# A change to a kernel

A Trainium2 kernel in raw Bass. Each change is traced through the code before it is run; then its result is given, and at the end why.

## The inputs

From the reference program:

~~~python
D_MODEL = 1024
BATCH = 1
SEQ = 256
DEPTH = 1
DEC_BATCH = 8
DEC_SEQ = 1
PAST_LEN = 2048
PAGE_SIZE = 128
N_META = 16
RET_HEADS = 4
RET_DK = 128
RET_DV = 256
RET_QK = RET_HEADS * RET_DK
RET_V = RET_HEADS * RET_DV
CHUNK = 128
LEAD_PAD = (-N_META) % CHUNK
ROPE_BASE = 10000.0
POOL_WINDOWS = (2, 4, 8, 16)
POOL_GROUPS = 4
POOL_GROUP_DIM = D_MODEL // 8
POOL_WIDTH = POOL_GROUPS * POOL_GROUP_DIM
POOL_BUF = max(POOL_WINDOWS) - 1
N_EXPERTS = 32
TOP_K = 4
D_FF = D_MODEL
SWIGLU_LIMIT = 7.0
SWIGLU_ALPHA = 1.702
MOE_BLOCK = 128
EPS = 1e-6
IN_WIDTHS = (RET_QK, RET_QK, RET_V, RET_V, POOL_WIDTH, D_MODEL, D_MODEL)
IN_TOTAL = sum(IN_WIDTHS)
IN_SPLITS = tuple(int(s) for s in np.cumsum(IN_WIDTHS)[:-1])
kernel_name = "gated_retention_pool_moe_step"
_drawn_inputs = setup_inputs
def setup_inputs(seed: int = 0) -> dict:
    key = jax.random.key(seed)
    ks = jax.random.split(key, 24)
    f32 = jnp.float32
    nrm = lambda k, shape, s: jax.random.normal(k, shape, f32) * s
    return {
        "x_prompt": nrm(ks[0], (BATCH, SEQ, D_MODEL), 1.0),
        "x_sample": nrm(ks[1], (DEC_BATCH, DEC_SEQ, D_MODEL), 1.0),
        "state_ret": nrm(ks[2], (DEPTH, DEC_BATCH, RET_HEADS, RET_DK, RET_DV), 0.5),
        "state_pool": nrm(ks[3], (DEPTH, DEC_BATCH, POOL_BUF, POOL_WIDTH), 1.0),
        "meta_tokens": nrm(ks[4], (N_META, D_MODEL), 1.0),
        "norm_mix": 1.0 + nrm(ks[5], (DEPTH, D_MODEL), 0.05),
        "w_in": nrm(ks[6], (DEPTH, D_MODEL, IN_TOTAL), D_MODEL ** -0.5),
        "ret_gn": 1.0 + nrm(ks[7], (DEPTH, RET_V), 0.05),
        "pool_w": nrm(ks[8], (DEPTH, POOL_GROUPS, POOL_GROUP_DIM, POOL_GROUP_DIM), POOL_GROUP_DIM ** -0.5),
        "pool_scale": 1.0 + nrm(ks[9], (DEPTH, POOL_WIDTH), 0.05),
        "w_ret_branch": nrm(ks[10], (DEPTH, RET_V, D_MODEL), RET_V ** -0.5),
        "w_pool_branch": nrm(ks[11], (DEPTH, POOL_WIDTH, D_MODEL), POOL_WIDTH ** -0.5),
        "w_out": nrm(ks[12], (DEPTH, D_MODEL, D_MODEL), D_MODEL ** -0.5),
        "norm_ffn": 1.0 + nrm(ks[13], (DEPTH, D_MODEL), 0.05),
        "w_router": nrm(ks[14], (DEPTH, D_MODEL, N_EXPERTS), D_MODEL ** -0.5),
        "b_router": nrm(ks[15], (DEPTH, N_EXPERTS), 0.01),
        "w_gate_up": nrm(ks[16], (DEPTH, N_EXPERTS, D_MODEL, 2 * D_FF), D_MODEL ** -0.5),
        "b_gate_up": nrm(ks[17], (DEPTH, N_EXPERTS, 2 * D_FF), 0.02),
        "w_down": nrm(ks[18], (DEPTH, N_EXPERTS, D_FF, D_MODEL), D_FF ** -0.5),
        "b_down": nrm(ks[19], (DEPTH, N_EXPERTS, D_MODEL), 0.02),
        "norm_final": 1.0 + nrm(ks[20], (D_MODEL,), 0.05),
    }
def setup_inputs(seed=0):
    import zlib
    import numpy as np
    out = dict(_drawn_inputs(seed))
    spreads = {}
    factors = {'b_gate_up': 5.648, 'b_down': 6.54}
    for name, (base, spread) in spreads.items():
        noise = np.random.default_rng([zlib.crc32(name.encode()), seed]).standard_normal(out[name].shape)
        drawn = base * np.exp(spread * noise) if base else spread * noise
        out[name] = __import__('jax').numpy.asarray(drawn.astype(out[name].dtype))
    for name, factor in factors.items():
        out[name] = (out[name] * factor).astype(out[name].dtype)
    return out
~~~

## The kernel

This version passes the check below. Parts that the changes do not touch are left out, as marked.

~~~python
from contextlib import ExitStack
import numpy as np
import concourse.bass as bass
from concourse import mybir
F32 = mybir.dt.float32
F32R = mybir.dt.float32r
I32 = mybir.dt.int32
U32 = mybir.dt.uint32
ALU = mybir.AluOpType
ACT = mybir.ActivationFunctionType
AX = mybir.AxisListType
P = 128
D = 1024
KD = D // P
WARM = 6
NPR, NS, NM = 256, 8, 16
NT = NPR + NS
NA = NT + NM
H, DK, DV = 4, 128, 256
PG = 4
WINDOWS = (2, 4, 8, 16)
PBUF = 15
NE = 32
TOPK = 4
CAP = 64
NPASS = -(-NT // CAP)
NPAIR = NE // 2
ALPHA, LIMIT = 1.702, 7.0
EPS = 1e-6
PAST = 2048
FAR = 4096.0
UNIT = 2048
SLOT = 2 * UNIT
RING = 8
RING_EARLY = 6
KC = KD // 2
HEAD = [(0, "gu", k) for k in range(KC)] + [(1, "gu", k) for k in range(KC)]
DOWN = [(0, "dn", q) for q in range(KC)]
BODY = [(0, "gu", k) for k in range(KC)] + DOWN + [(1, "gu", k) for k in range(KC)]
LAST = HEAD + DOWN + [(1, "dn", q) for q in range(KC)]
PASS = len(HEAD) + (NPAIR - 2) * len(BODY) + len(LAST)
assert PASS % RING == 0 and 2 * len(BODY) % RING == 0 and NPAIR % 2 == 0
BIAS_AT = 9
ADDS = KD * (NPAIR - 1)
GATHERS = NPAIR + 1
V0, K0, Q0, P0, G0, GA0, GB0 = 0, 8, 12, 16, 20, 28, 36
PROJ = [*range(8, 16), *range(4, 8), *range(0, 4), *range(24, 28), *range(16, 24), *range(28, 36), *range(36, 44)]
N_IN = len(PROJ)
T_POOL, T_YB, T_YA, T_OUT, T_END = 44, 48, 56, 64, 72
AUX_BANKS = {}
AUX_AFTER = {n: [] for n in range(-1, T_END)}
def _aux(after, name, banks):
    AUX_BANKS[name] = banks
    AUX_AFTER[after].append(name)
# ... lines 55 to 73 left out
AUX = [a for n in range(-1, T_END) for a in AUX_AFTER[n]]
AUX_AT = {a: i for i, a in enumerate(AUX)}
def bank_owner(i):
    last = 0
    for j in range(i):
        if set(AUX_BANKS[AUX[j]]) & set(AUX_BANKS[AUX[i]]):
            last = j + 1
    return last
CHUNKS = ([("in", n) for n in range(0, N_IN, 2)] + [("pb", c) for c in range(2)]
          + [("ret", c) for c in range(4)] + [("out", c) for c in range(4)])
MIX_SLOTS = 4
C_PB = N_IN // 2
C_RET, C_OUT = C_PB + 2, C_PB + 6
def last_tile(i):
    kind, c = CHUNKS[i]
    return {"in": c + 1, "pb": T_YB + 4 * c + 3, "ret": T_YA + 2 * c + 1, "out": T_OUT + 2 * c + 1}[kind]
ROOT_AFTER = {21: 0, 23: 1, 34: 2}
CONST = {}
# ... lines 92 to 97 left out
N_CONST = _o + (-_o) % 4
EARLY = CONST["before"][0]
N_KEPT = CONST["cos"][0]
def constants():
    c = np.zeros((P, N_CONST), np.float32)
    def put(name, v):
        o, w = CONST[name]
        c[:, o:o + w] = v
# ... lines 106 to 129 left out
    put("fold", np.tile(np.eye(NE), (P // NE, 1)))
    put("eps", EPS)
    return c
def log_decay():
    return np.log1p(-np.exp2(np.float32(-5.0) - np.arange(H, dtype=np.float32))).astype(np.float32)
CHUNK_DEC = [float(np.exp(np.float32(P) * g)) for g in log_decay()]
STEP_DEC = [float(np.exp(g)) for g in log_decay()]
def build(nc, ins, outs):
# ... lines 138 to 140 left out
    with ExitStack() as ctx:
        def sem(name):
            return ctx.enter_context(nc.semaphore(name))
        mixer_only = ExitStack()
        def sb(name, n, dt=F32, where=ctx):
            return where.enter_context(nc.sbuf_tensor(name, [P, n], dt))
        def msb(name, n):
            return sb(name, n, F32, mixer_only)
        ring = sb("ring", RING_EARLY * SLOT)
        def slot(s):
            if s < RING_EARLY:
                return ring[:, s * SLOT:(s + 1) * SLOT]
            return late_ring[:, (s - RING_EARLY) * SLOT:(s - RING_EARLY + 1) * SLOT]
        def unit(u):
            return ring[:, u * UNIT:(u + 1) * UNIT]
        early = [4 * UNIT]
        def in_ring(n):
            o = early[0]
            early[0] += n
            assert early[0] <= 8 * UNIT
            return ring[:, o:o + n]
# ... lines 162 to 172 left out
        def const(name):
            o, w = CONST[name]
            return consts[:, o:o + w] if o < N_KEPT else mix_consts[:, o - N_KEPT:o - N_KEPT + w]
# ... lines 176 to 182 left out
        small = sb("small", 136)
        stats = small[:, 0:24].rearrange("p (h s) -> p h s", h=H)
        moments = small[:, 24:32].rearrange("p (h s) -> p h s", h=H)
        spread = small[:, 32:36]
        sumsq, rms, rstd = small[:, 40:44], small[:, 44:47], small[:, 48:51]
        top = small[:, 56:80].rearrange("p (t j) -> p t j", t=3)
        neg_top = small[:, 80:83]
# ... lines 190 to 192 left out
        passes_f = small[0:1, 104:105]
        y_sums, y_sum = small[:, 112:118], small[:, 118:121]
        ffn_pairs = small[:, 128:136]
        top_i = sb("top_i", 24, U32).rearrange("p (t j) -> p t j", t=3)
# ... lines 197 to 202 left out
        vk = msb("vk", 2 * D + 2 * H * DK + DV + 2 * DK)
        mix_consts = msb("mix_consts", N_CONST - N_KEPT)
        p_ext_all = msb("p_ext", PG * (NM + NPR))
        win_all = msb("win", 2 * (NM + NPR))
        assert KD * NA + vk.shape[1] + N_CONST - N_KEPT + PG * (NM + NPR) + 2 * (NM + NPR) >= (RING - RING_EARLY) * SLOT
        x_kept = msb("x_kept", KD * NA).rearrange("p (k t) -> p k t", k=KD)
        qk = msb("qk", H * NT + H * NA)
        q_T = qk[:, 0:H * NT].rearrange("p (h t) -> p h t", h=H)
        k_T = qk[:, H * NT:].rearrange("p (h t) -> p h t", h=H)
        gate_a = qk[:, 0:KD * NT].rearrange("p (k t) -> p k t", k=KD)
        tok = vk[:, 0:3 * D].rearrange("p (t d) -> p t d", t=3)
        v_tok = vk[:, 0:2 * D].rearrange("p (t v) -> p t v", t=2)
        k_tok = vk[:, 2 * D:2 * D + 2 * H * DK].rearrange("p (t d) -> p t d", t=2)
        small_rows = vk[:, 2 * D + 2 * H * DK:]
        v_few, k_few, k_meta = small_rows[:, 0:DV], small_rows[:, DV:DV + DK], small_rows[:, DV + DK:]
        o_s = normed[:, 2, 0:DV]
        gate_b = vk[:, 0:KD * NT].rearrange("p (k t) -> p k t", k=KD)
        p_ext = p_ext_all.rearrange("p (g t) -> p g t", g=PG)
        win = win_all.rearrange("p (s t) -> p s t", s=2)
        rstd_row = win_all[:, 0:NA]
        pooled = msb("pooled", PG * NT).rearrange("p (g t) -> p g t", g=PG)
        rs = msb("rs", 2 * H * DV)
        rows = rs[:, 0:D]
        ret_s = rs.rearrange("p (s h v) -> p s h v", s=2, h=H)
        sc = msb("sc", 2 * H * P)
        scores = sc.rearrange("p (c h i) -> p c h i", c=2, h=H)
        qd_all = msb("qd", 2 * H * P)
        qd = qd_all.rearrange("p (c h i) -> p c h i", c=2, h=H)
        match = qd_all[:, 0:3 * TOPK * NE].rearrange("p (t j e) -> p t j e", t=3, j=TOPK)
        pool_w = msb("pool_w", PG * P).rearrange("p (g e) -> p g e", g=PG)
        w_router = msb("w_router", KD * NE).rearrange("p (k e) -> p k e", k=KD)
        b_router = msb("b_router", NE)
        logit_parts = msb("logit_parts", NT)
        squares = qk[:, D:2 * D]
        squares_last, squares_sum = (sc[:, a:a + 3 * P] for a in (0, 3 * P))
        both_squares = sc[:, 0:6 * P]
        mixer_only.close()
        late_ring = sb("late_ring", (RING - RING_EARLY) * SLOT)
        x_T = sb("x_T", KD * P).rearrange("p (k j c) -> p k j c", k=KD, j=2)
        act_T = sb("act_T", 2 * KD * CAP).rearrange("p (j k c) -> p j k c", j=2, k=KD)
        h_raw = sb("h_raw", 2 * D).rearrange("p (j f) -> p j f", j=2)
        hg, hu, hs = (sb(n, KD * CAP).rearrange("p (m c) -> p m c", m=KD) for n in ("hg", "hu", "hs"))
        out_hi, out_lo = sb("out_hi", D, F32R), sb("out_lo", D, F32R)
        one_hot, pair_hot, gated = (sb(n, 3 * P).rearrange("p (t j c) -> p t j c", t=3, j=2)
                                    for n in ("one_hot", "pair_hot", "gated"))
        w_final = sb("w_final", D)
        b_dn = sb("b_dn", D)
        g_T = sb("g_T", NT)
        g_b = sb("g_b", NT)
        hot_T, hot_last = (sb(n, NT, F32R) for n in ("hot_T", "hot_last"))
        slot_gates = sb("slot_gates", 4)
        slot_gate, slot_gate_last = (slot_gates[:, i:i + 1] for i in range(2))
        out_sq = sb("out_sq", D)[:, :]
        y_squares = (h_raw[:, 0], h_raw[:, 1], out_sq)
        y_rows = y_squares
        act_last = out_sq.rearrange("p (j k c) -> p j k c", j=2, k=KD)
        psum = ctx.enter_context(nc.psum_tensor("psum", [P, 8, 512], F32))
        def banks(a, n=1):
            return psum[:, a:a + n].rearrange("p b c -> p (b c)")
        def y_tok(t):
            return banks((0, 2, 6)[t], 2)
        Y_HALVES = [(n, t) for n in range(2) for t in (0, 1, 2)]
        x_in = [sem(f"x_in{t}") for t in range(3)]
        ident_in, consts_in, rows_in, hist_in, misc_in, final_in = (
            sem(n) for n in ("ident_in", "consts_in", "rows_in", "hist_in", "misc_in", "final_in"))
        wmix_in = [sem(f"wmix_in{s}") for s in range(MIX_SLOTS)]
        state_in = [sem(f"state_in{s}") for s in range(4)]
# ... lines 270 to 283 left out
        y_squared, y_turned, xn_ready, router_ready, totals_done = (
            sem(n) for n in ("y_squared", "y_turned", "xn_ready", "router_ready", "totals_done"))
        squares_summed, sq_few = sem("squares_summed"), sem("sq_few")
        parts_done, parts_took = sem("parts_done"), sem("parts_took")
        logits_done, neg_ready, exp_ready, chosen_ready, placed, passes_ready, place_ready = (
# ... lines 289 to 306 left out
        ffn_in, b_gu_in, gates_ready = (sem(n) for n in ("ffn_in", "b_gu_in", "gates_ready"))
        y_full, y_sq, y_summed, y_weighted, y_rms, y_rstd, y_ready, y_s_ready = (
            sem(n) for n in ("y_full", "y_sq", "y_summed", "y_weighted", "y_rms", "y_rstd", "y_ready", "y_s_ready"))
        class Steps:
            def __init__(self, eng, s):
                self.eng, self.s, self.n, self.base = eng, s, 0, 0
            def __call__(self, ins):
                self.n += 1
                ins.then_inc(self.s, 1)
                return ins
            def wait(self):
                self.eng.wait_ge(self.s, self.n + self.base)
        def wait_taken(eng, n):
            if n < T_YB:
                eng.wait_ge(act_took, n + 1)
            else:
                eng.wait_ge(dve_took, n - T_YB + 1)
        TILES = ((0, P), (P, P), (2 * P, NS))
        gu_w = ins["w_gate_up"].rearrange("l e (k p i) f -> (l e) p k (i f)", p=P, i=2)
        dn_w = ins["w_down"].rearrange("l e (k p i) f -> (l e) p k (i f)", p=P, i=4)
        def chunk_slot(chunks, c, b=0):
            return (c if chunks is HEAD else len(HEAD) + b * len(BODY) + c) % RING
        def chunk_number(r, chunks, p, c):
            if chunks is HEAD:
                return PASS * r + c
            return PASS * r + len(BODY) * (p - 1) + len(HEAD) + c
        def chunk_there(r, chunks, p, c, b=0):
            before = c if chunks is HEAD else len(HEAD) + b * len(BODY) + c
            whole = 16 * (PASS // RING) * r + 16 * (before // RING + 1)
            if chunks is HEAD:
                return whole
            return whole + 16 * len(BODY) // RING * (p - b - 1)
# ... lines 339 to 360 left out
        def _(sp):
# ... lines 362 to 365 left out
            for t in range(2):
                sp.dma_start(tok[:, t, :], x_prompt[0, t * P:(t + 1) * P, :]).then_inc(x_in[t], 16)
            sp.wait_ge(cleared, 2)
            sp.dma_start(tok[0:NS, 2, :], x_sample.rearrange("b s d -> (b s) d")).then_inc(x_in[2], 16)
            sp.dma_start(tok[NS:NS + NM, 2, :], meta).then_inc(x_in[2], 16)
            def mix_chunk(i):
                kind, c = CHUNKS[i]
# ... lines 373 to 408 left out
            def stream(r, chunks, p, b=0):
                for c in range(len(chunks)):
                    if chunks is LAST and chunks[c][1] == "dn" and chunks[c][2] % 2 == 0:
                        continue
                    sp.wait_ge(used, chunk_number(r, chunks, p, c) - RING + 1)
                    load_chunk(sp, chunks, p, c, b)
# ... lines 415 to 438 left out
        def _(pool):
            step = Steps(pool, pool_step)
            nc.gpsimd.memset(small[:, 0:4], 1.0).then_inc(cleared, 1)
            nc.gpsimd.memset(y_sums, 0.0).then_inc(zeroed, 1)
            nc.gpsimd.memset(tok[:, 2, :], 0.0).then_inc(cleared, 1)
            nc.gpsimd.memset(place[:, :, :], FAR).then_inc(zeroed, 1)
            nc.gpsimd.memset(k_few[:, :], 0.0).then_inc(few_cleared, 1)
# ... lines 446 to 458 left out
            def only_k(b):
                if b >= 2:
                    pool.wait_ge(aux_done, AUX_AT[("outer", b - 2)] + 1)
                nc.gpsimd.tensor_scalar(k_only[:, b % 2], k_few, const("of_row")[:, b:b + 1], None,
                                        ALU.mult).then_inc(k_only_ready, 1)
# ... lines 464 to 469 left out
            for g, w in enumerate(WINDOWS):
                pool.wait_ge(act_took, P0 + g + 1)
                src, lag = p_ext[:, g], 1
                for i in range(g + 1):
                    dst = win[:, i % 2]
                    step(nc.gpsimd.tensor_tensor(dst[:, 2 * lag - 1:n], src[:, 2 * lag - 1:n],
                                                 src[:, lag - 1:n - lag], ALU.add))
                    step.wait()
                    src, lag = dst, 2 * lag
                step(nc.gpsimd.tensor_scalar(src[:, NM:n], src[:, NM:n], 1.0 / w, None, ALU.mult))
                pool.wait_ge(aux_took, AUX_AT[("hist",)] + 1)
                step(nc.gpsimd.tensor_tensor(hist_sum[:, g], hist_sum[:, g], p_s[:, g], ALU.add))
                step.wait()
                step(nc.gpsimd.tensor_scalar(hist_sum[:, g], hist_sum[:, g], 1.0 / w, None, ALU.mult))
                step(nc.gpsimd.tensor_tensor(pooled[:, g, 0:NPR], src[:, NM:n], p_ext[:, g, NM:n], ALU.subtract))
                step.wait()
                nc.gpsimd.tensor_tensor(pooled[:, g, NPR:NT], hist_sum[:, g], p_s[:, g],
                                        ALU.subtract).then_inc(pooled_ready, 1)
# ... lines 488 to 518 left out
        def _(pe):
# ... lines 520 to 594 left out
            def read_state(b):
                pe.wait_ge(aux_took, AUX_AT[("outer", b)] + 1)
                for h in range(H):
                    last = mm(psum[32 * h:32 * h + 32, 3, 0:DV], q_only[:, h, b], state_s[:, b % 4, h], start=b == 0,
                              stop=b == NS - 1)
                last.then_inc(outer_read, 1)
            def add_parts(blocks):
                pe.wait_ge(dve_took, T_OUT + blocks[-1] - T_YB + 1)
                for d in blocks:
                    g = d % 4
                    last = mm(psum[NE * g:NE * (g + 1), 7, 0:NT], w_router[:, d], y_T[:, d], start=d < 4,
                              stop=d >= 3)
                return last
            def fold_parts():
                pe.wait_ge(parts_took, 1)
                for t in (0, 2, 1):
                    c0, n = TILES[t]
                    mm(psum[0:n, 3, t * NE:(t + 1) * NE], logit_parts[:, c0:c0 + n], const("fold"), start=t == 0, stop=False)
            def add_last_logits():
                d = KD - 1
                pe.wait_ge(dve_took, T_OUT + d - T_YB + 1)
                for t in (0, 2, 1):
                    c0, n = TILES[t]
                    last = mm(psum[0:n, 3, t * NE:(t + 1) * NE], y_T[:, d, c0:c0 + n], w_router[:, d], start=False,
                              stop=False)
                last.then_inc(logits_done, 1)
            def add_squares(of, final):
                for t in range(3):
                    last = mm(psum[:, 3, 3 * NE + t:3 * NE + t + 1], of[:, t * P:(t + 1) * P], ones[:, 0:1], start=False,
                              stop=final and t == 2)
                return last
# ... lines 626 to 707 left out
            def keep_busy(bank, n):
                for i in range(n):
                    mm(psum[:, bank, 0:NT], ident, y_T[:, i], start=True, stop=True)
# ... lines 711 to 718 left out
            def count_tokens():
                for t in range(3):
                    last = mm(psum[:, 3, 0:NE], ones, chosen[:, t], start=t == 0, stop=t == 2)
                last.then_inc(totals_done, 1)
# ... lines 723 to 745 left out
            def down_rows(slots, hidden, h, i, n):
                for j in range(2):
                    w = slot(slots[j])[:, i * D + n * 512:i * D + (n + 1) * 512]
                    last = mm(psum[j * CAP:(j + 1) * CAP, 4 + n], hidden[:, j, 4 * h + i], w, start=h == 0 and i == 0,
                              stop=h == 1 and i == 3)
                if h == 1 and i == 3 and n == 0:
                    last.then_inc(down_half, 1)
                return last
            def down_there(r, chunks, p, c, b=0):
                slots = [chunk_slot(chunks, c + j, b) for j in range(2)]
                for j in range(2):
                    pe.wait_ge(expert_in[slots[j]], chunk_there(r, chunks, p, c + j, b))
                return slots
            def use_down(r, chunks, p, c, b=0):
                slots = down_there(r, chunks, p, c, b)
                h = chunks[c][2] // 2
                order = [(i, n) for n in range(2) for i in range(4)] if h else [(i, n) for i in range(4)
                                                                              for n in range(2)]
                for i, n in order:
                    last = down_rows(slots, act_T, h, i, n)
                last.then_inc(used, 2)
# ... lines 767 to 789 left out
            def hold_clock(r):
                pe.wait_ge(zeros_ready, r + 1)
                mm(psum[:, 0], one_hot[:, 0].rearrange("p j c -> p (j c)"), consts[:, 0:512], start=False, stop=False)
            def turn_hidden(r, p, j):
                for m in range(KD):
                    if m % 4 == 0:
                        pe.wait_ge(raw_ready, 2 * NE * r + 4 * p + 2 * j + 1 + m // 4)
                    f0 = m // 4 * 4 * P + m % 4
                    last = pe.transpose(psum[:, 6 + m // 4, (m % 4) * P:(m % 4 + 1) * P],
                                        h_raw[:, j, f0:f0 - m % 4 + 4 * P:4], ident)
                last.then_inc(hidden_turned, 1)
            def gather(r, g, half, bank, part=None):
                blocks = range(4 * half, 4 * half + 4) if part is None else range(4 * half + 2 * part, 4 * half + 2 * part + 2)
                if half == 0 and part != 1:
                    pe.wait_ge(one_hot_ready, GATHERS * r + g + 1)
                for k in blocks:
                    d0 = k // 2 * 2 * P + k % 2
                    for t in range(3):
                        last = mm(psum[:, bank + half, (k % 4) * P:(k % 4 + 1) * P],
                                  normed[:, t, d0:d0 - k % 2 + 2 * P:2],
                                  one_hot[:, t].rearrange("p j c -> p (j c)"), start=t == 0, stop=t == 2)
                if part != 0:
                    last.then_inc(gathered, 1)
            def turn_gates(r):
                pe.wait_ge(gates_ready, r + 1)
                for t, (c0, n) in enumerate(TILES):
                    last = pe.transpose(psum[0:NE, 3, c0:c0 + n], gates[0:n, t], ident[0:n, 0:n])
                last.then_inc(gates_turned, 1)
            def turn_gated(r, p, bank):
                pe.wait_ge(gated_ready, NPAIR * r + p + 1)
                for t in range(3):
                    last = pe.transpose(psum[:, bank, t * P:(t + 1) * P], gated[:, t].rearrange("p j c -> p (j c)"), ident)
                last.then_inc(gated_turned, 1)
            def scatter(r, s, tiles, bias=False):
                for d in tiles:
                    if d >= 2:
                        pe.wait_ge(y_added, ADDS * r + KD * s + d)
                    o, c = psum[:, 6 + d % 2, 0:NT], slice(d * P, (d + 1) * P)
                    if bias:
                        mm(o, b_dn[0:NE, c], g_b[0:NE, :], start=True, stop=True).then_inc(scattered, 1)
                    else:
                        mm(o, out_hi[:, c], hot_T[:, :], start=True, stop=False)
                        mm(o, out_lo[:, c], hot_T[:, :], start=False, stop=True).then_inc(scattered, 1)
            def turn_y(t):
                c0, n = TILES[t]
                for d in range(KD):
                    mm(y_tok(t)[0:n, d * P:(d + 1) * P], y_T[:, d, c0:c0 + n], ident, start=d % 4 == 0, stop=False,
                       is_transpose=True)
            def top_up(n, t, hot, final):
                c0, rows_n = TILES[t]
                o, c = y_tok(t)[0:rows_n, n * 512:(n + 1) * 512], slice(n * 512, (n + 1) * 512)
                mm(o, hot[:, c0:c0 + rows_n], out_hi[:, c], start=False, stop=False)
                return mm(o, hot[:, c0:c0 + rows_n], out_lo[:, c], start=False, stop=final)
            def y_back(past):
                pe.wait_ge(y_kept, 3 * past + 3)
                for d in range(KD):
                    if d >= 2:
                        pe.wait_ge(y_restored, KD * past + d - 1)
                    for t, (c0, n) in enumerate(TILES):
                        last = pe.transpose(psum[:, 4 + d % 2, c0:c0 + n], y_rows[t][0:n, d * P:(d + 1) * P], ident[0:n, 0:n])
                    last.then_inc(y_returned, 1)
            def load_passes():
                pe.wait_ge(passes_ready, 1)
                return pe.value_load(passes_i[0:1, 0:1], min_val=1, max_val=NPASS)
# ... lines 854 to 955 left out
            def finish(passes):
                for n, t in Y_HALVES:
                    if t == 0:
                        pe.wait_ge(out_split, 2 * NPAIR * passes + n)
                    top_up(n, t, hot_last, True).then_inc(y_full, 1)
            passes = one_pass(0)
            with pe.If(passes < 2):
# ... lines 963 to 976 left out
        def _(act_e):
            step = Steps(act_e, act_step)
            A = nc.scalar.activation
# ... lines 980 to 984 left out
            for t in range(2):
                act_e.wait_ge(x_in[t], 16)
                A(squares, tok[:, t], ACT.Square, accum_out=sumsq[:, t:t + 1]).then_inc(sq_done, 1)
                act_e.wait_ge(sq_done, t + 1)
            act_e.wait_ge(sq_few, 1)
            act_e.wait_ge(ident_in, 16)
            A(rms, sumsq[:, 0:3], ACT.Sqrt, bias=const("eps")[:, 0:1], scale=1.0 / D).then_inc(rms_done, 1)
            for k in range(KD):
                act_e.wait_ge(x_turned, k + 1)
                nc.scalar.copy(x_kept[:, k], psum[:, k, 0:NA]).then_inc(kept, 1)
            for n in range(T_YB):
# ... lines 996 to 1028 left out
                if n in ROOT_AFTER:
                    i = ROOT_AFTER[n]
                    heads = 1 if i == 2 else H
                    act_e.wait_ge(spread_ready, i + 1)
                    A(spread[:, 0:heads], moments[:, 0:heads, 1], ACT.Sqrt, bias=const("eps")[:, 0:1]).then_inc(
                        spread_rooted, 1)
            A(small[:, 1:2], small[:, 0:1], ACT.Sqrt)
# ... lines 1036 to 1044 left out
            def exponents():
                act_e.wait_ge(neg_ready, 1)
                for t, (_, n) in enumerate(TILES):
                    A(expd[0:n, t], logits[0:n, t], ACT.Exp, bias=neg_top[0:n, t:t + 1]).then_inc(exp_ready, 1)
                A(sumsq[0:1, 0:1], sumsq[0:1, 0:1], ACT.Silu).then_inc(out_split, 1)
            def take_hidden(r, p, j, last):
                act_e.wait_ge(half_done, NE * r + 2 * p + j + 1)
                nc.scalar.copy(h_raw[:, j, 0:512], psum[:, 2 * j]).then_inc(raw_ready, 1)
                act_e.wait_ge(used, last + 1)
                nc.scalar.copy(h_raw[:, j, 512:D], psum[:, 2 * j + 1]).then_inc(raw_ready, 1)
            def silu(r, p, j):
                act_e.wait_ge(gate_clipped, NE * r + 2 * p + j + 1)
                A(hs[:, :, :], hg[:, :, :], ACT.Silu, scale=ALPHA).then_inc(silu_ready, 1)
            def take_gates(r, p, bank, gate):
                act_e.wait_ge(gated_turned, NPAIR * r + p + 1)
                A(g_T[:, :], psum[:, bank, 0:NT], ACT.Copy, accum_out=gate).then_inc(g_T_ready, 1)
            def take_down(r, p, last, gate):
                act_e.wait_ge(down_half, NPAIR * r + p + 1)
                act_e.wait_ge(g_T_ready, NPAIR * r + p + 1)
                A(out_hi[:, 0:512], psum[:, 4], ACT.Copy, scale=gate).then_inc(out_ready, 1)
                act_e.wait_ge(used, last + 1)
                A(out_hi[:, 512:D], psum[:, 5], ACT.Copy, scale=gate).then_inc(out_ready, 1)
            def load_passes():
                act_e.wait_ge(passes_ready, 1)
                return act_e.value_load(passes_i[0:1, 0:1], min_val=1, max_val=NPASS)
# ... lines 1070 to 1098 left out
            def finish(passes):
                for i, (n, t) in enumerate(Y_HALVES):
                    rows_n = TILES[t][1]
                    c = slice(n * 512, (n + 1) * 512)
                    act_e.wait_ge(y_full, i + 1)
                    A(y_squares[t][0:rows_n, c], y_tok(t)[0:rows_n, c], ACT.Square,
                      accum_out=y_sums[0:rows_n, 3 * n + t:3 * n + t + 1]).then_inc(y_sq, 1)
                act_e.wait_ge(y_summed, 1)
                A(rms, y_sum, ACT.Sqrt, bias=const("eps")[:, 0:1], scale=1.0 / D).then_inc(y_rms, 1)
                act_e.wait_ge(y_weighted, 6)
                act_e.wait_ge(y_rstd, 1)
# ... lines 1110 to 1125 left out
        def _(dve):
            V = nc.vector
            step = Steps(dve, dve_step)
            def aux(a):
# ... lines 1130 to 1150 left out
                elif kind == "hist":
                    for g, w in enumerate(WINDOWS):
                        rows_g = ps[:, g * P:g * P + NS * PBUF].rearrange("p (b t) -> p b t", b=NS)
                        last = V.tensor_reduce(hist_sum[:, g], rows_g[:, :, PBUF - w + 1:], AX.X, ALU.add)
                elif kind == "s_meta":
                    last = V.tensor_copy(ret_s[:, 0], psum[:, bank:bank + H, 0:DV])
# ... lines 1157 to 1161 left out
                elif kind == "s_next":
                    c = a[1]
                    for h in range(H):
                        last = V.scalar_tensor_tensor(ret_s[:, 1 - c, h], ret_s[:, c, h], CHUNK_DEC[h],
                                                      banks(bank, 2)[:, h * DV:(h + 1) * DV], ALU.mult, ALU.add)
                elif kind == "o":
                    last = group_norm(a[1], banks(bank, 2), H)
# ... lines 1169 to 1171 left out
                elif kind == "outer":
                    b = a[1]
                    dve.wait_ge(state_in[b % 4], 16 * (b // 4 + 1))
                    for h in range(H):
                        last = V.scalar_tensor_tensor(state_s[:, b % 4, h], state_s[:, b % 4, h], STEP_DEC[h],
                                                      psum[:, bank + h, 0:DV], ALU.mult, ALU.add)
                elif kind == "z_s":
                    dve.wait_ge(act_took, GA0)
                    z_s = z_T[:, :, NPR:NT].rearrange("p (h v) b -> p h v b", v=2)
                    step(V.tensor_tensor(z_s, z_s, ps[:, 0:2 * P].rearrange("p (v h c) -> p h v c", v=2, h=H)[
                        :, :, :, 0:NS], ALU.mult))
                    step.wait()
                    last = V.tensor_tensor(z_T[:, :, NPR:NT], z_T[:, :, NPR:NT], gn_w.rearrange(
                        "p (k b) -> p k b", b=1).broadcast_to([P, KD, NS]), ALU.mult)
                elif kind == "z":
                    j = a[1]
                    last = V.scalar_tensor_tensor(z_T[:, j, 0:NPR], ps[:, 0:NPR], gn_w[:, j:j + 1], z_T[:, j, 0:NPR],
                                                  ALU.mult, ALU.mult)
                last.then_inc(aux_took, 1)
            def group_norm(i, ps, heads):
                for h in range(heads):
                    step(V.bn_stats(stats[:, h], ps[:, h * DV:(h + 1) * DV]))
                step.wait()
                for h in range(heads):
                    last = V.bn_aggr(moments[:, h], stats[:, h])
                last.then_inc(spread_ready, 1)
                dve.wait_ge(spread_rooted, i + 1)
                step(V.reciprocal(spread[:, 0:heads], spread[:, 0:heads]))
                step.wait()
                for h in range(heads):
                    last = V.tensor_scalar(normed[:, i, h * DV:(h + 1) * DV], ps[:, h * DV:(h + 1) * DV],
                                           moments[:, h, 0:1], spread[:, h:h + 1], ALU.subtract, ALU.mult)
                return last
            dve.wait_ge(x_in[2], 32)
            for n in range(2):
                step(V.bn_stats(stats[:, 2 + n], tok[:, 2, n * 512:(n + 1) * 512]))
            step.wait()
            step(V.bn_aggr(moments[:, 0], stats[:, 2:4].rearrange("p n s -> p (n s)")))
            step.wait()
            step(V.tensor_tensor(moments[:, 1, 0:1], moments[:, 0, 0:1], moments[:, 0, 0:1], ALU.mult))
            step.wait()
            step(V.tensor_tensor(moments[:, 1, 0:1], moments[:, 1, 0:1], moments[:, 0, 1:2], ALU.add))
            step.wait()
            V.tensor_scalar(sumsq[:, 2:3], moments[:, 1, 0:1], float(D), None, ALU.mult).then_inc(sq_few, 1)
            dve.wait_ge(rms_done, 1)
            V.reciprocal(rstd, rms).then_inc(rstd_ready, 1)
            dve.wait_ge(rstd_turned, 1)
            V.tensor_copy(rstd_row, psum[:, 0, 0:NA]).then_inc(rstd_row_ready, 1)
            dve.wait_ge(params_turned, 1)
            V.tensor_copy(params[:, 0:28], psum[:, 1, 0:28]).then_inc(params_ready, 1)
            dve.wait_ge(rstd_row_ready, 1)
            dve.wait_ge(params_ready, 1)
            for k in range(KD):
                dve.wait_ge(kept, k + 1)
                V.scalar_tensor_tensor(u_T[:, k], x_kept[:, k], norm_mix[:, k:k + 1], rstd_row, ALU.mult,
                                       ALU.mult).then_inc(u_ready, 1)
            for n in range(T_OUT):
                if K0 <= n < P0:
                    j = n - K0
                    dve.wait_ge(act_took, n + 1)
                    if j == 0:
                        dve.wait_ge(consts_in, 32)
                    s = DK ** -0.5 if j < H else 1.0
                    w = NA if j < H else NT
                    x, y = rope_x[:, j % 2, 0:w], rope_y[:, j % 2, 0:w]
                    step(V.scalar_tensor_tensor(x, x, s, const("cos")[:, 0:w], ALU.mult, ALU.mult))
                    step(V.scalar_tensor_tensor(y, y, s, const("sin")[:, 0:w], ALU.mult, ALU.mult))
                    step.wait()
                    if j < H:
                        V.tensor_tensor(k_T[:, j], x, y, ALU.add).then_inc(roped, 1)
                    else:
                        h = j - H
                        if h == 0:
                            dve.wait_ge(few_cleared, 2)
                        own = q_only[:, h].rearrange("p b c -> p (b c)")[:, 0:33 * NS - 32:33]
                        step(V.tensor_tensor(own, x[:, NPR:NT], y[:, NPR:NT], ALU.add))
                        V.tensor_tensor(q_T[:, h], x[:, 0:NT], y[:, 0:NT], ALU.add).then_inc(roped, 1)
                        if h == H - 1:
                            dve.wait_ge(roped, 8)
# ... lines 1251 to 1255 left out
                elif T_YA <= n:
# ... lines 1257 to 1260 left out
                    step(V.tensor_tensor(gate_a[:, d], psum[:, n % 3, 0:NT], gate_a[:, d], ALU.mult))
                    step.wait()
                    V.tensor_tensor(gate_a[:, d], gate_a[:, d], gate_b[:, d], ALU.add).then_inc(dve_took, 1)
                for a in AUX_AFTER[n]:
                    aux(a)
# ... lines 1266 to 1268 left out
            for n in range(T_OUT, T_END):
                d = n - T_OUT
                dve.wait_ge(tile_done, n + 1)
                if d == 0:
                    dve.wait_ge(zeroed, 6)
                V.tensor_tensor(y_T[:, d], psum[:, n % 3, 0:NT], x_kept[:, d, 0:NT], ALU.add).then_inc(dve_took, 1)
                dve.wait_ge(dve_took, n - T_YB + 1)
                if 0 < d < KD - 1:
                    step(V.tensor_tensor(squares_last[:, 0:NT], y_T[:, d], y_T[:, d], ALU.mult))
                    step.wait()
                    V.tensor_tensor(squares_sum[:, 0:NT], squares_sum[:, 0:NT], squares_last[:, 0:NT], ALU.add).then_inc(y_squared, 1)
                    dve.wait_ge(y_squared, d + 1)
                else:
# ... lines 1282 to 1286 left out
            for t, (_, n) in enumerate(TILES):
                step(V.scalar_tensor_tensor(logits[0:n, t], psum[0:n, 3, t * NE:(t + 1) * NE], rstd[0:n, t:t + 1],
                                            b_router[0:n, :], ALU.mult, ALU.add))
            step.wait()
            for t, (_, n) in enumerate(TILES):
                step(V.max(top[0:n, t], logits[0:n, t]))
            step.wait()
            for t, (_, n) in enumerate(TILES):
                step(V.max_index(top_i[0:n, t], top[0:n, t], logits[0:n, t]))
            step.wait()
            step(V.tensor_copy(top_f[:, :, :], top_i[:, :, :]))
            step.wait()
            step(V.tensor_tensor(match,
                                 const("experts").rearrange("p (t j e) -> p t j e", t=1, j=1).broadcast_to(
                                     [P, 3, TOPK, NE]),
                                 top_f[:, :, 0:TOPK].rearrange("p t (j e) -> p t j e", e=1).broadcast_to(
                                     [P, 3, TOPK, NE]), ALU.is_equal))
            step.wait()
            V.tensor_reduce(chosen[:, :, :], match.rearrange("p t j e -> p t e j"), AX.X, ALU.add).then_inc(
                chosen_ready, 1)
            dve.wait_ge(chosen_ready, 1)
            step(V.tensor_scalar(place[:, :, 1:NE + 1], chosen[:, :, :], -FAR, FAR, ALU.mult, ALU.add))
            step.wait()
            dve.wait_ge(placed, 1)
            step(V.tensor_tensor(place[:, :, 1:NE + 1], place[:, :, 1:NE + 1],
                                 psum[:, 2, 0:3 * NE].rearrange("p (t e) -> p t e", t=3), ALU.add))
            step.wait()
            iota = const("iota").rearrange("p (t j c) -> p t j c", t=1, j=1).broadcast_to([P, 3, 2, CAP])
            def same_place(out, c0):
                return V.tensor_tensor(out, iota, place[:, :, bass.ds(c0, 2)].rearrange(
                    "p t (j c) -> p t j c", c=1).broadcast_to([P, 3, 2, CAP]), ALU.is_equal)
            def choose_first():
                same_place(one_hot, 1).then_inc(one_hot_ready, 1)
            def take_x(r, g, bank):
                for half in range(2):
                    k = slice(4 * half, 4 * half + 4)
                    dve.wait_ge(gathered, 2 * GATHERS * r + 2 * g + 1 + half)
                    V.tensor_tensor(x_T[:, k].rearrange("p k j c -> p k (j c)"),
                                    psum[:, bank + half].rearrange("p (k c) -> p k c", k=4),
                                    ffn_pairs[:, k].rearrange("p (k c) -> p k c", c=1).broadcast_to([P, 4, P]),
                                    ALU.mult).then_inc(x_ready, 1)
            def take_one_x(half, bank, j, to):
                k = slice(4 * half, 4 * half + 4)
                return V.tensor_tensor(x_T[:, k, to], psum[:, bank + half].rearrange("p (k j c) -> p k j c", k=4, j=2)[:, :, j],
                                       ffn_pairs[:, k].rearrange("p (k c) -> p k c", c=1).broadcast_to([P, 4, CAP]),
                                       ALU.mult)
            def take_last_x(r):
                for half in range(2):
                    dve.wait_ge(gathered, 2 * GATHERS * r + 2 * NPAIR + 1 + half)
                    take_one_x(half, 2, 0, 0).then_inc(x_ready, 1)
                V.memset(one_hot[:, :, :, :], 0.0).then_inc(zeros_ready, 1)
            def take_first_x(r, half):
                dve.wait_ge(gathered, 2 * GATHERS * r + 1 + half)
                take_one_x(half, 4, 0, 1).then_inc(x_ready, 1)
                take_one_x(half, 4, 1, 0).then_inc(x_second_ready, 1)
            def take_second_x(r):
                for half in range(2):
                    dve.wait_ge(gathered, 2 * GATHERS * r + 3 + half)
                    take_one_x(half, 0, 1, 1).then_inc(x_ready, 1)
# ... lines 1346 to 1352 left out
            step(V.tensor_reduce(most, psum[0:1, 3, 0:NE], AX.X, ALU.max))
            step.wait()
            step(V.tensor_scalar(beyond, const("passes")[0:1], most, None, ALU.is_lt))
            step.wait()
            step(V.tensor_reduce(passes_f, beyond, AX.X, ALU.add))
            step.wait()
            V.tensor_copy(passes_i[0:1, 0:1], passes_f).then_inc(passes_ready, 1)
            dve.wait_ge(exp_ready, 3)
            dve.wait_ge(chosen_ready, 1)
            step(V.tensor_tensor(gates[:, :, :], expd[:, :, :], chosen[:, :, :], ALU.mult))
            step.wait()
            step(V.tensor_reduce(gate_sum, gates[:, :, :], AX.X, ALU.add))
            step.wait()
            step(V.tensor_scalar(gate_sum, gate_sum, 1e-30, None, ALU.max))
            step.wait()
            step(V.reciprocal(gate_rec, gate_sum))
            step.wait()
            V.tensor_tensor(gates[:, :, :], gates[:, :, :],
                            gate_rec.rearrange("p (t a) -> p t a", a=1).broadcast_to([P, 3, NE]),
# ... lines 1372 to 1376 left out
            def bias(e, m0):
                return b_gu[:, bass.ds(e, 1), m0:m0 + KD].rearrange("p a (m c) -> p (a m) c", c=1).broadcast_to(
                    [P, KD, CAP])
            def choose(r, g):
                dve.wait_ge(gathered, 2 * GATHERS * r + 2 * g)
                same_place(one_hot, 2 * g).then_inc(one_hot_ready, 1)
            def take_down(r, p, gate):
                for n in range(2):
                    c = slice(n * 512, (n + 1) * 512)
                    dve.wait_ge(out_ready, 2 * NPAIR * r + 2 * p + 1 + n)
                    V.scalar_tensor_tensor(out_lo[:, c], psum[:, 4 + n], gate, out_hi[:, c].bitcast(F32), ALU.mult,
                                           ALU.subtract).then_inc(out_split, 1)
            def take_hot(r, p, hot):
                dve.wait_ge(g_T_ready, NPAIR * r + p + 1)
                V.tensor_scalar(hot[:, :], g_T[:, :], 0.0, None, ALU.is_gt).then_inc(hot_ready, 1)
            def gate_pair(r, p):
                same_place(pair_hot, 2 * p + 1).then_inc(pair_hot_ready, 1)
                dve.wait_ge(pair_hot_ready, NPAIR * r + p + 1)
                V.tensor_tensor(gated, pair_hot, gates_s[:, :, bass.ds(2 * p, 2)].rearrange(
                    "p t (j c) -> p t j c", c=1).broadcast_to([P, 3, 2, CAP]), ALU.mult).then_inc(gated_ready, 1)
            def before_silu(r, p, j):
                e, n = 2 * p + j, NE * r + 2 * p + j
                turned = banks(6, 2).rearrange("p (m s c) -> p m s c", m=KD, s=2)
                dve.wait_ge(hidden_turned, n + 1)
                V.tensor_tensor(hg, turned[:, :, 0], bias(e, 0), ALU.add).then_inc(gate_biased, 1)
                V.tensor_tensor(hu, turned[:, :, 1], bias(e, KD), ALU.add).then_inc(hidden_took, 1)
                dve.wait_ge(gate_biased, n + 1)
                V.tensor_scalar(hg, hg, LIMIT, None, ALU.min).then_inc(gate_clipped, 1)
                dve.wait_ge(hidden_took, n + 1)
                V.tensor_scalar(hu, hu, LIMIT, -LIMIT, ALU.min, ALU.max).then_inc(up_clipped, 1)
            def after_silu(r, p, j, hidden):
                n = NE * r + 2 * p + j
                dve.wait_ge(up_clipped, n + 1)
                dve.wait_ge(silu_ready, n + 1)
                V.scalar_tensor_tensor(hidden[:, j], hu, 1.0, hs, ALU.add, ALU.mult).then_inc(act_ready, 1)
            def add_scattered(r, n):
                for d in range(KD):
                    dve.wait_ge(scattered, ADDS * r + KD * n + d + 1)
                    V.tensor_tensor(y_T[:, d], y_T[:, d], psum[:, 6 + d % 2, 0:NT], ALU.add).then_inc(y_added, 1)
            def load_passes():
                dve.wait_ge(passes_ready, 1)
                return dve.value_load(passes_i[0:1, 0:1], min_val=1, max_val=NPASS)
# ... lines 1419 to 1431 left out
                        gate_pair(r, p - 1)
                        before_silu(r, p, 0)
                        take_x(r, p + 1, 2)
                        dve.wait_ge(used, chunk_number(r, BODY, p, 2 * KC - 1) + 1)
                        after_silu(r, p, 0, act_T)
                        take_hot(r, p - 1, hot_T)
                        take_down(r, p - 1, slot_gate)
                        add_scattered(r, p - 1 + added)
                bodies(1, BIAS_AT, 0)
                add_scattered(r, BIAS_AT - 1)
                bodies(BIAS_AT, NPAIR - 1, 1)
                p = NPAIR - 1
                before_silu(r, p - 1, 1)
                after_silu(r, p - 1, 1, act_T)
                choose(r, p + 1)
                gate_pair(r, p - 1)
                take_last_x(r)
                before_silu(r, p, 0)
                after_silu(r, p, 0, act_last)
                take_hot(r, p - 1, hot_T)
                dve.wait_ge(gated_turned, NPAIR * r + p)
                gate_pair(r, p)
                take_hot(r, p, hot_last)
                before_silu(r, p, 1)
                after_silu(r, p, 1, act_last)
                take_down(r, p - 1, slot_gate)
                take_down(r, p, slot_gate_last)
                return load_passes() if known is None else known
            def finish(passes):
                dve.wait_ge(final_in, 16)
                for i, (n, t) in enumerate(Y_HALVES):
                    c = slice(n * 512, (n + 1) * 512)
                    rows_n = TILES[t][1]
                    dve.wait_ge(y_sq, i + 1)
                    if i == 5:
                        V.tensor_tensor(y_sum, y_sums[:, 0:3], y_sums[:, 3:6], ALU.add).then_inc(y_summed, 1)
                    V.tensor_tensor(normed[0:rows_n, t, c], y_tok(t)[0:rows_n, c], w_final[0:rows_n, c], ALU.mult).then_inc(
                        y_weighted, 1)
                dve.wait_ge(y_rms, 1)
                V.reciprocal(rstd, rms).then_inc(y_rstd, 1)
                dve.wait_ge(y_weighted, 6)
                dve.wait_ge(y_rstd, 1)
                V.tensor_scalar(normed[:, 0], normed[:, 0], rstd[:, 0:1], None, ALU.mult).then_inc(y_first_ready, 1)
                V.tensor_scalar(normed[0:NS, 2], normed[0:NS, 2], rstd[0:NS, 2:3], None, ALU.mult).then_inc(y_s_ready, 1)
            passes = one_pass(0)
            with dve.If(passes < 2):
                finish(1)
            with dve.Else():
                with dve.Fori(0, NPASS - 1) as past:
                    r = past + 1
                    with dve.If(passes > r):
                        V.tensor_scalar(place[:, :, :], place[:, :, :], float(CAP), None, ALU.subtract).then_inc(
                            place_ready, 1)
                        dve.wait_ge(place_ready, r)
                        dve.wait_ge(y_whole, r)
                        choose_first()
                        for d in range(KD):
                            dve.wait_ge(y_returned, KD * past + d + 1)
                            V.tensor_copy(y_T[:, d], psum[:, 4 + d % 2, 0:NT]).then_inc(y_restored, 1)
                        for half in range(2):
                            take_first_x(r, half)
                        one_pass(r, passes)
                finish(passes)
_INS = ["x_prompt", "x_sample", "state_ret", "state_pool", "meta_tokens", "norm_mix", "w_in", "ret_gn", "pool_w",
        "pool_scale", "w_ret_branch", "w_pool_branch", "w_out", "norm_ffn", "w_router", "b_router", "w_gate_up",
        "b_gate_up", "w_down", "b_down", "norm_final"]
_OUTS = [(1, NPR, D), (NS, 1, D), (1, 1, H, DK, DV), (1, 1, PBUF, PG * P), (1, NS, H, DK, DV), (1, NS, PBUF, PG * P)]
def kernel(**inputs):
    import numpy as _np
    import concourse.bacc as _bacc
    from concourse.bass_utils import run_bass_kernel_spmd as _run
    nc = _bacc.Bacc("TRN2", target_bir_lowering=False, num_devices=1)
    arrays = {f"in_{n}": _np.ascontiguousarray(inputs[n]) for n in _INS}
    arrays["in_consts"] = constants()
    ins = {n[3:]: nc.dram_tensor(n, a.shape, F32, kind="ExternalInput").ap() for n, a in arrays.items()}
    outs = [nc.dram_tensor(f"out_{i}", s, F32, kind="ExternalOutput").ap() for i, s in enumerate(_OUTS)]
    build(nc, ins, outs)
    r = _run(nc, [arrays], core_ids=[0])
    return tuple(r.results[0][f"out_{i}"] for i in range(len(_OUTS)))
~~~

## The check

Each version is built for the chip and then run in the instruction-level simulator with its race detector on. The run must end, and the outputs must be finite and agree with the reference within bounds. A version can fail by a data race, a semaphore race, a deadlock, NaN or inf, wrong values, a read of memory that it has not written, or a refusal by the build. The simulator fills memory that was never written with NaN and refuses most reads of bytes that still belong to an earlier tile.

## Change 1, to the kernel above

~~~diff
--- before.py
+++ after.py
@@ -1462,11 +1462,11 @@
                 for i, (n, t) in enumerate(Y_HALVES):
                     c = slice(n * 512, (n + 1) * 512)
                     rows_n = TILES[t][1]
-                    dve.wait_ge(y_sq, i + 1)
-                    if i == 5:
-                        V.tensor_tensor(y_sum, y_sums[:, 0:3], y_sums[:, 3:6], ALU.add).then_inc(y_summed, 1)
+                    dve.wait_ge(y_full, i + 1)
                     V.tensor_tensor(normed[0:rows_n, t, c], y_tok(t)[0:rows_n, c], w_final[0:rows_n, c], ALU.mult).then_inc(
                         y_weighted, 1)
+                dve.wait_ge(y_sq, 6)
+                V.tensor_tensor(y_sum, y_sums[:, 0:3], y_sums[:, 3:6], ALU.add).then_inc(y_summed, 1)
                 dve.wait_ge(y_rms, 1)
                 V.reciprocal(rstd, rms).then_inc(y_rstd, 1)
                 dve.wait_ge(y_weighted, 6)
~~~

### Trace

1. The diff has one hunk, in the `finish` of the vector block.
   - The per-piece wait changes from `y_sq` at `i + 1` to `y_full` at `i + 1`. It guards a vector read of `y_tok(t)[0:rows_n, c]` in PSUM and a write of `normed[0:rows_n, t, c]`.
   - The `y_sum` add moves from before piece 5's multiply to after the loop, behind `dve.wait_ge(y_sq, 6)`. It touches `y_sums`, `y_sum` and `y_summed`.

2. Banks per piece. `y_tok(t)` is `banks((0, 2, 6)[t], 2)`, and column slice n selects the bank inside the pair. `Y_HALVES` is (0,0), (0,1), (0,2), (1,0), (1,1), (1,2), so pieces 0 to 5 use banks 0, 2, 6, 1, 3, 7. Tiles 0 and 1 cover 128 partitions, tile 2 covers 8.

3. Who touches these banks in `finish`.
   - TensorE: `top_up(n, t, hot_last, True).then_inc(y_full, 1)`. Its two matmuls into piece i end before `y_full` reaches i + 1, since matmuls complete in program order and the increment is on the second one.
   - ScalarE: `act_e.wait_ge(y_full, i + 1)`, then `A(y_squares[t][0:rows_n, c], y_tok(t)[0:rows_n, c], ACT.Square, ...)`, which reads piece i and increments `y_sq`.
   - VectorE after the change: `dve.wait_ge(y_full, i + 1)`, then a `tensor_tensor` reading the same piece i.

4. Question: does anything still order the ScalarE read against the VectorE read of piece i? Before the change, `dve.wait_ge(y_sq, i + 1)` held the vector read until the Square had completed. Now both engines wait for the same value of `y_full`. The scalar loop has no wait on `y_weighted` inside it; its `act_e.wait_ge(y_weighted, 6)` comes after the loop. The vector loop has no wait on `y_sq` inside it. So no edge remains in either direction.

5. Run piece 0. `y_full` reaches 1 when the second matmul into bank 0 completes. ScalarE then reads bank 0, partitions 0-127, 512 columns. VectorE, if it has reached `finish` and passed `final_in`, starts reading the same 512 columns of bank 0. Its last work before is `take_down(r, p, slot_gate_last)`, whose final increment of `out_split` is what TensorE waits for in `pe.wait_ge(out_split, 2 * NPAIR * passes + n)` for n = 1; for n = 0 the needed value is one less. VectorE may therefore be a little late for piece 0, still in the second half of the split.

6. Middle piece 3 (bank 1). TensorE needs the last `out_split`, so VectorE has completed its last split by then. Both engines then work down the same list. ScalarE's reads with an accumulator and VectorE's 512-element multiplies are of comparable length, and each starts piece i as soon as it is full and the engine is free. Overlap on a bank is readily reached. Piece 5 (bank 7, partitions 0-7) is the same shape.

7. Is read against read a fault? The Trainium skill's PSUM page states that two engines on one bank and quadrant at once raise `PSUM_COLLISION`, reads against reads included, with ScalarE-read against VectorE-read measured and colliding readers mostly getting wrong data. The check counts a PSUM bank conflict among data races. All four quadrants are shared for tiles 0 and 1, and quadrant 0 for tile 2, so different quadrants do not rescue it.

8. Is the sharing avoided elsewhere by design? The printed `before_silu` reads banks 6-7 on VectorE alone, `take_down` on ScalarE is followed on VectorE by `dve.wait_ge(out_ready, ...)` before reading bank `4 + n`. That wait orders the two engines on the bank, as the removed `y_sq` wait did here.

9. SBUF side of the hunk. Squares go to `h_raw` and `out_sq`, products to `normed`; those are distinct buffers. `normed` was last read by `gather` on TensorE; the gathers of the last pair precede `take_last_x`, which waits `gathered` at the full count of the pass. No conflict comes from the earlier start. `w_final` is covered by `final_in` at 16.

10. Moved add. `y_sq` at 6 means all six Squares with their accumulator outputs have completed, the increments all coming from one in-order engine. `y_sum` is written once, then `y_summed` releases `A(rms, y_sum, ACT.Sqrt, ...)`. `y_rms` then releases the reciprocal. ScalarE's wait on `y_weighted` at 6 is met by vector work that needs only `y_full`, so there is no cycle. `y_full` is monotone with a single incrementer; two engines waiting on it is legal, so no semaphore race follows.

11. Weighing. Numbers, dependencies for the sum, and progress all hold. The remaining finding is the unordered ScalarE and VectorE reads of one PSUM bank in each of six pieces, on `finish(1)` and `finish(passes)` alike. A checker that flags unordered bank access, or simultaneous access, should meet it at the first shared piece. The forecast is a data race as a PSUM bank conflict; the doubt is only whether read against read is reported.

Verdict before the run: it fails with a data race (chance of passing: 14 in 100).

### Result

The version failed with a data race.

~~~text
PsumBankConflict: PSUM bank conflict (core 0): Activation READ(psum) and the earlier DVE READ(psum) both use PSUM bank 0, partitions 0-31, and nothing orders them: the earlier instruction is DVE instruction #651 and engine Activation is only synchronized with DVE instructions through #649.
Prior Instruction I-6285 : DVE TensorTensor wait:S[y_full]>=1 out=[dt.float32@normed_set:[[3072, 128], [1, 512]]] in=[dt.float32@psum_set:[[4096, 128], [1, 512]], dt.float32@w_final_set:[[1024, 128], [1, 512]]] op=AluOpType.mult  update:S[y_weighted]++1
Current Instruction I-5284 : ACT Activation wait:S[y_full]>=1 out=[dt.float32@h_raw_set:[[2048, 128], [1, 512]], dt.float32@small_set+112:[[136, 128], [1, 1]]] in=[dt.float32@psum_set:[[4096, 128], [1, 512]], 0, 1, 0] func=ActivationFunctionType.Square  update:S[y_sq]++1
~~~

## Trying a fix

Step 4 found this: DVE TensorTensor #651 and the ACT Square both wait only for `y_full` at 1 and read bank 0; ACT is synchronized through #649. The new `dve.wait_ge(y_full, i + 1)` dropped the order. ACT waiting for `y_weighted` restores it and keeps the early multiply.

~~~diff
--- before.py
+++ after.py
@@ -1102,4 +1102,5 @@
                     c = slice(n * 512, (n + 1) * 512)
                     act_e.wait_ge(y_full, i + 1)
+                    act_e.wait_ge(y_weighted, i + 1)
                     A(y_squares[t][0:rows_n, c], y_tok(t)[0:rows_n, c], ACT.Square,
                       accum_out=y_sums[0:rows_n, 3 * n + t:3 * n + t + 1]).then_inc(y_sq, 1)
~~~

Each multiply increments `y_weighted` on completion, so Square i starts only after the vector read of the same bank, in all six pieces and both `finish` calls. The vector loop waits only for `y_full`, and its `y_sq` wait comes after all six multiplies, so no cycle arises. The counts are 1 to 6 from one in-order engine. Left-out lines could hide another fault, but the printed dependencies favour a pass. Chance of passing: 93 in 100.

The patched version passed the check.

The pass confirms that one wait on `y_weighted` at i + 1 orders all six shared reads in the run, with the moved `y_sum` add kept; no chip ran it. It cures the fault and adds no second order. What it gives up is the freedom of each Square to start before the multiply of its piece. The later `act_e.wait_ge(y_weighted, 6)` now repeats a wait already met. The lines show no other place to mend.

## Why change 1 failed

The Trainium skill's PSUM page decides the case: two engines on one bank and quadrant at once collide, reads against reads included. `y_full` comes from TensorE, so it orders each reader after the matmuls and neither reader against the other. Before the change, the vector wait on `y_sq`, which the completed Square increments, kept each pair apart.

A chip would be at risk too: that page measures colliding ScalarE and VectorE reads mostly returning wrong data. This kernel on a chip: not run.

The trace in hindsight. The forecast of the failure was right. Step 4 decided it, and step 7 supplied the rule.

Step 10 is false in "vector work that needs only `y_full`": `dve.wait_ge(final_in, 16)` also stands before that loop, as step 5 notes. The conclusion of no cycle is unaffected, and the patched version, which makes ScalarE wait for that vector work piece by piece, ran to its end.

Two counts hold on a recount: pieces 0 to 5 use banks 0, 2, 6, 1, 3, 7, and the last gather wait is 2 * 16 + 2 = 34 = 2 * `GATHERS` in pass 0.

The result settles the doubt of step 11, whether read against read is reported, at piece 0. No report reached the other five pieces, which have the same two waits in the failing version.

To carry over. When a wait on one PSUM reader's completion is replaced by a wait on the producer, check whether both engines now read the same bank and quadrant with no order between them; two reads by different engines conflict there.
